# A change to a kernel

A Trainium2 kernel in Tile. Each change is traced through the code before it is run; then its result is given, and at the end why.

## The inputs

From the reference program:

~~~python
D_MODEL = 1024
BATCH = 1
SEQ = 128
DEPTH = 2
DEC_BATCH = 1
DEC_SEQ = 1024
PAST_LEN = 128
GRID_W = 64
N_MIXERS = 2
N_LRU_LAYERS = (DEPTH + 1) // 2
N_SG_LAYERS = DEPTH // 2
LRU_WIDTH = (4 * D_MODEL // 3) // 128 * 128
LRU_HEADS = LRU_WIDTH // 128
LRU_BLOCK = LRU_WIDTH // LRU_HEADS
LRU_C = 8.0
CONV_W = 4
CHUNK = 128
SG_WIDTH = 2 * D_MODEL
SG_GROUPS = 8
SG_GROUP_DIM = SG_WIDTH // SG_GROUPS
N_EXPERTS = 16
EC_FACTOR = 2
EXPERT_FF = D_MODEL
RMS_EPS = 1e-6
POS_BASE = 10000.0
kernel_name = 'hybrid_rglru_sgmlp_ec_diffusion_step'
~~~

The reference program's inputs, by name, type and shape:

~~~text
x_prompt: float32 [1, 128, 1024]
x_sample: float32 [1, 1024, 1024]
state_lru: float32 [1, 1, 2, 1280]
c: float32 [1, 1024]
c_ctx: float32 [1024]
norm1_g: float32 [2, 1024]
norm2_g: float32 [2, 1024]
w_mod: float32 [2, 1024, 6144]
b_mod: float32 [2, 6144]
lru_w_in: float32 [1, 1024, 2560]
lru_conv_w: float32 [1, 4, 1280]
lru_conv_b: float32 [1, 1280]
lru_w_a: float32 [1, 2, 10, 128, 128]
lru_b_a: float32 [1, 2, 1280]
lru_w_x: float32 [1, 2, 10, 128, 128]
lru_b_x: float32 [1, 2, 1280]
lru_lam: float32 [1, 2, 1280]
lru_w_out: float32 [1, 1280, 1024]
sg_w_in: float32 [1, 1024, 4096]
sg_norm_g: float32 [1, 2048]
sg_w_s: float32 [1, 8, 128, 128]
sg_b_s: float32 [1, 8, 128]
sg_w_out: float32 [1, 2048, 1024]
moe_router: float32 [2, 1024, 16]
moe_w_gate: float32 [2, 16, 1024, 1024]
moe_w_up: float32 [2, 16, 1024, 1024]
moe_w_down: float32 [2, 16, 1024, 1024]
final_norm_g: float32 [1024]
~~~

## The kernel

This version passes the check below. Parts that the changes do not touch are left out, as marked.

~~~python
import math
from contextlib import ExitStack
import concourse.bass as bass
import concourse.tile as tile
from concourse import mybir
from concourse._compat import with_exitstack
F32 = mybir.dt.float32
F32R = mybir.dt.float32r
BF = mybir.dt.bfloat16
I32 = mybir.dt.int32
AF = mybir.ActivationFunctionType
OP = mybir.AluOpType
AX = mybir.AxisListType
PSUM = bass.MemoryType.PSUM
DRAM = bass.MemoryType.DRAM
D = 1024
NS = 1024
NP = 128
P = 128
KD = D // P
DEPTH = 2
LW = 1280
NH = LW // P
SGW = 2048
SGG = 8
NE = 16
# ... lines 27 to 29 left out
NCH = 9
W = 1158
WP = W // 3
PCOL = 1027
# ... lines 34 to 44 left out
):
    nc = tc.nc
    V, A, PE, G, SP = nc.vector, nc.scalar, nc.tensor, nc.gpsimd, nc.sync
    def pool_of(es, name, bufs=1, space=None):
        kw = {} if space is None else {"space": space}
        return es.enter_context(tc.tile_pool(name=name, bufs=bufs, reuse_waits="tile", **kw))
    cp = ctx.enter_context(tc.tile_pool(name="cp", bufs=1))
    sm = ctx.enter_context(tc.tile_pool(name="sm", bufs=2))
    dp = ctx.enter_context(tc.tile_pool(name="dp", bufs=1, space=DRAM))
# ... lines 54 to 60 stand in the diff
    mt_d = dp.tile([NCH, P, NK * P], F32, name="mt_d")
    y_d = dp.tile([NS + NP, 512], F32, name="y_d")
    cond = cp.tile([P, KD, 2], F32, name="cond")
    A.dma_start(cond[:, :, 0], c_ctx.rearrange("(p k) -> p k", k=KD))
    A.dma_start(cond[:, :, 1], c.rearrange("o (p k) -> (o p) k", k=KD))
    ident = cp.tile([P, P], F32, name="ident")
    A.dma_start(ident, k_ident)
    sc = cp.tile([P, KD, 32], F32, name="sc")
    V.memset(sc, 0.0)
    A.activation(sc[:, :, 0:2], cond, AF.Silu)
    before = cp.tile([P, P], BF, name="before")
    slot1 = cp.tile([P, P], BF, name="slot1")
    ones = cp.tile([P, P], BF, name="ones")
    V.memset(ones, 1.0)
# ... lines 75 to 80 stand in the diff
        s = sm.tile([P, NCH], F32, tag="rs_s", name="rss" + name)[:, :width]
        A.activation(s, v, AF.Sqrt)
        return v, s
    def rstd_end(out, v, s, width, name):
        r = sm.tile([P, NCH], F32, tag="rs_r", name="rsr" + name)[:, :width]
        V.reciprocal(r, s)
        t = sm.tile([P, NCH], F32, tag="rs_t", name="rst" + name)[:, :width]
        V.tensor_mul(t, r, r)
        V.tensor_mul(t, t, v)
        V.tensor_scalar(t, t, -0.5, 1.5, op0=OP.mult, op1=OP.add)
        V.tensor_mul(out, r, t)
    def split(raw, hi, lo):
        A.copy(hi, raw)
        V.tensor_sub(lo, raw, hi)
# ... lines 95 to 103 stand in the diff
            self.ps = None
        def load(self, k):
            wt = self.wt[k] = self.wpool.tile([P, self.width], F32, tag="wm", name=f"wm{self.id}_{k}",
# ... lines 107 to 169 stand in the diff
        return 1 if ch < 8 else 0
# ... lines 171 to 181 stand in the diff
            self.xnp = carry.tile([P, D], F32, tag="xnp", name=f"xnp{l}")
# ... lines 183 to 189 stand in the diff
            for n in range(2):
                cs = slice(512 * n, 512 * (n + 1))
                V.tensor_mul(t[:, cs], yps[n], self.g1[m][:, cs])
            V.tensor_add(xt, xt, t)
            G.dma_start(x_d[rows(ch), :], xt)
            ss = sm.tile([P, 1], F32, tag="ss", name=f"pss{l}_{ch}")
            A.activation(t, xt, AF.Square, accum_out=ss)
            r = sm.tile([P, 1], F32, tag="rstd", name=f"prstd{l}_{ch}")
            rstd_end(r, *rstd_var(ss, D, 1, f"p{l}_{ch}"), 1, f"p{l}_{ch}")
            xn = self.xn[ch] = self.xnp if ch == 8 else t
            V.tensor_scalar_mul(xn, xt, r)
            if ch < 8:
                G.dma_start(xn_d[rows(ch), :], xn)
        def turn(self, ch):
            l, m, xn = self.l, conds(ch), self.xn.pop(ch)
            s, sh = NORM[l, 2]
            hT = self.hT[ch] = self.pool.tile([P, KD, P], F32, tag="hT", name=f"hT{l}_{ch}")
# ... lines 207 to 213 stand in the diff
        def logits(self, ch):
            l, hT = self.l, self.hT.pop(ch)
            pl = self.ps.tile([P, P], F32, tag="misc", name=f"pl{l}_{ch}", bufs=1)
            for h in range(2):
                for q in range(4):
                    PE.matmul(pl[32 * q:32 * q + 32, :], self.rt[:, 4 * h + q, :], hT[:, 4 * h + q, :],
# ... lines 220 to 222 left out
            pz = self.ps.tile([P, NE], F32, tag="misc", name=f"pz{l}_{ch}", bufs=1)
# ... lines 224 to 242 left out
        V.tensor_reduce(mx, e, axis=AX.X, op=OP.add)
        V.reciprocal(mx, mx)
        V.tensor_tensor(af[:, n0:n1], e, mx[:, :, None].to_broadcast([P, n, NE]), op=OP.mult)
    class Route:
        def __init__(self, l, lg, keep, pool, pspool):
            self.l, self.lg, self.ps = l, lg, pspool
            self.af = keep.tile([P, NCH, NE], F32, name=f"af{l}")
            self.posm = keep.tile([P, 8, NE], F32, name=f"posm{l}")
            self.info = keep.tile([P, 8, NE, 5], BF, name=f"info{l}")
            def small(name, shape, dt=F32):
                return pool.tile(shape, dt, tag="rt_" + name, name=f"{name}{l}", bufs=1)
            self.ex = small("ex", [P, 8, NE])
            self.cands = [small(f"cand{i}", [P, 4, NE]) for i in range(2)]
            self.mask = small("mask", [P, 3, 8, NE], BF)
            self.ge = small("ge", [P, 2, 8, NE], BF)
            self.run = small("run", [P, 9, 2, NE], BF)
            self.need = small("need", [P, NE])
            self.t0 = small("t0", [P, 8, NE])
            self.t1 = small("t1", [P, 8, NE])
# ... lines 262 to 273 left out
                ps = self.ps.tile([P, 3, NE], F32, tag="misc", name=f"cnt{self.l}_{r}", bufs=1)
# ... lines 275 to 279 left out
        def finish(self):
# ... lines 281 to 287 left out
            pp = self.ps.tile([P, 2, 8, NE], F32, tag="tr", name=f"pre{l}")
            PE.matmul(pp, before, ge, start=True, stop=False)
            PE.matmul(pp, ones, run[:, 0:8].rearrange("p c t e -> p t c e"), start=False, stop=True)
            pc = self.ps.tile([P, NE], F32, tag="misc", name=f"cgt{l}", bufs=1)
# ... lines 292 to 304 left out
            V.tensor_copy(info[:, :, :, 3], t0)
            V.tensor_tensor(t0, t0, info[:, :, :, 3], op=OP.subtract)
            V.tensor_copy(info[:, :, :, 4], t0)
# ... lines 308 to 315 stand in the diff
        eh = ExitStack()
# ... lines 317 to 327 stand in the diff
            SP.dma_start(t, win[:, :, kind * LW + P * h:kind * LW + P * (h + 1)])
            raw[kind, h] = t
        def split_w(kind, h):
            r = raw.pop((kind, h))
            wh = wp.tile([P, KD, P], F32R, tag="whi", name=f"wh{kind}_{h}", bufs=2)
            wl = wp.tile([P, KD, P], F32R, tag="wlo", name=f"wl{kind}_{h}", bufs=2)
            split(r, wh, wl)
            ready[kind, h] = wh, wl
        def load_g(h):
            g = graw[h] = wp.tile([P, 4, P], F32, tag="graw", name=f"gr{h}", bufs=1)
            for d in range(2):
                SP.dma_start(g[:, 2 * d], lru_w_a[0, d, h])
                SP.dma_start(g[:, 2 * d + 1], lru_w_x[0, d, h])
        def split_g(h):
            gh = wp.tile([P, 4, P], F32R, tag="ghi", name=f"gh{h}", bufs=1)
            gl = wp.tile([P, 4, P], F32R, tag="glo", name=f"gl{h}", bufs=1)
            split(graw.pop(h), gh, gl)
            return gh, gl
# ... lines 346 to 424 stand in the diff
        lam = par[:, 90:110]
        q = [pp.tile([P, 20], F32, name=f"sp_{i}") for i in range(4)]
        A.activation(q[0], lam, AF.Abs)
        A.activation(q[0], q[0], AF.Exp, scale=-1.0)
# ... lines 429 to 436 left out
        V.tensor_mul(q[2], q[2], q[0])
        V.tensor_scalar(q[3], lam, -1.0, 0.0, op0=OP.mult, op1=OP.max)
        V.tensor_add(q[2], q[2], q[3])
# ... lines 440 to 462 stand in the diff
            wh, wl = ready.pop((kind, h))
            ps = h3(f"pj{kind}_{h}")
            def one(i, k):
                cs = slice(WP * i, WP * (i + 1))
                PE.matmul(ps[:, i, 0:WP], wh[:, k], hi[:, k, cs], start=(k == 0), stop=False)
                PE.matmul(ps[:, i, 0:WP], wh[:, k], lo[:, k, cs], start=False, stop=False)
                PE.matmul(ps[:, i, 0:WP], wl[:, k], hi[:, k, cs], start=False, stop=(k == KD - 1))
# ... lines 470 to 482 left out
        def tmp(tag, name, bufs=1, dt=F32):
            return tp.tile([P, W], dt, tag=tag, name=name, bufs=bufs)
        def conv(h, ps):
# ... lines 486 to 494 left out
            xh = tmp("xh", f"xh{h}", dt=F32R)
            xl = tmp("xl", f"xl{h}", dt=F32R)
            split(xc, xh, xl)
            return xc, xh, xl
        def ri(h, d, j, xh, xl, gh, gl):
            ps = h3(f"ri{h}_{d}_{j}")
            for i in range(3):
                cs = slice(WP * i, WP * (i + 1))
                o = ps[:, i, 0:WP]
                PE.matmul(o, gh[:, 2 * d + j], xh[:, cs], start=True, stop=False)
                PE.matmul(o, gh[:, 2 * d + j], xl[:, cs], start=False, stop=False)
                PE.matmul(o, gl[:, 2 * d + j], xh[:, cs], start=False, stop=True)
# ... lines 507 to 513 stand in the diff
                V.tensor_tensor_scan(*ops, init, op0=OP.mult, op1=OP.add)
            G.tensor_copy(fin[:, n:n + 1], hv[:, NS + NP - 1:NS + NP] if d == 0 else hv[:, NS:NS + 1])
        def gate_out(h, hv, gt):
            V.tensor_add(hv[0][:, 0:NS + NP], hv[0][:, 0:NS + NP], hv[1][:, 0:NS + NP])
            V.tensor_mul(hv[0][:, 0:NS], hv[0][:, 0:NS], gt[:, 0:NS])
            V.tensor_mul(hv[0][:, NS:NS + NP], hv[0][:, NS:NS + NP], gt[:, PCOL:PCOL + NP])
            G.dma_start(hg_d[h], hv[0][:, 0:NS + NP])
# ... lines 521 to 534 stand in the diff
        xb = conv(0, ps)
        gg = split_g(0)
        load_w(0, 1)
        load_g(1)
        last = None
        for h in range(NH):
            more = h + 1 < NH
            xc, xh, xl = xb
# ... lines 543 to 547 left out
            gt = tmp("gt", f"gt{h}", 2)
# ... lines 549 to 551 left out
            ti, tr, tau, pr_, pi_ = {}, {}, {}, {}, {}
# ... lines 553 to 599 left out
            hv = [tmp("ae", f"hv{h}_0", 2)]
            scan(h, 0, hv[0], tau[0], ti[0])
            V.scalar_tensor_tensor(ae[1], ae[1], 1.0, sq[1], op0=OP.add, op1=OP.mult)
            V.tensor_mul(ti[1], ti[1], ae[1])
            def last(h=h, hv=hv, a=tau[1], u=ti[1], gt=gt):
                hv.append(tmp("ae", f"hv{h}_1", 2))
                scan(h, 1, hv[1], a, u)
# ... lines 607 to 622 stand in the diff
        eo = ExitStack()
        op_ = pool_of(eo, "l0o", 2)
        ps3 = pool_of(eo, "l0ps3", 2, PSUM)
        who = op_.tile([P, NH, D], F32R, name="who", bufs=1)
        wlo = op_.tile([P, NH, D], F32R, name="wlo", bufs=1)
# ... lines 628 to 632 left out
        def load_wo(h):
            wor[h] = op_.tile([P, D], F32, tag="wor", name=f"wor{h}", bufs=3)
            SP.dma_start(wor[h], lru_w_out[0, rows(h)])
        def split_hg(ch):
            hh = op_.tile([P, NH, P], F32R, tag="hgh", name=f"hgh{ch}")
            hl = op_.tile([P, NH, P], F32R, tag="hgo", name=f"hgo{ch}")
            split(hgs.pop(ch), hh, hl)
            return hh, hl
# ... lines 641 to 649 stand in the diff
        def mod_load():
# ... lines 651 to 672 stand in the diff
            PE.matmul(yps[:, n], hh[:, h], who[:, h, cs], start=(h == 0), stop=False)
            PE.matmul(yps[:, n], hh[:, h], wlo[:, h, cs], start=False, stop=False)
            PE.matmul(yps[:, n], hl[:, h], who[:, h, cs], start=False, stop=(h == NH - 1))
        def y_of(ch):
            return ps3.tile([P, 2, 512], F32, tag="y", name=f"y0_{ch}")
        for ch in range(8):
# ... lines 679 to 691 left out
            else:
# ... lines 693 to 700 left out
                if ch + 2 < NCH:
                    load_hg(ch + 2)
                post.fetch(ch)
                for h in range(5, NH):
                    ymm(ch, hh, hl, yps, 1, h)
# ... lines 706 to 718 stand in the diff
        work = [lambda n=n, h=h: ymm(8, hh, hl, yps, n, h) for n in range(2) for h in range(NH)]
        for f in work[:7]:
            f()
        post.turn(7)
        for f in work[7:11]:
            f()
        post.logits(7)
        route = Route(0, post.lg, carry, op_, ps3)
# ... lines 727 to 747 stand in the diff
    def sgu_mixer(carry_of):
        NT = NS + NP
        es = ExitStack()
        kp = pool_of(es, "l1k")
        wsh = kp.tile([P, SGG, P], F32R, name="wsh")
        wsl = kp.tile([P, SGG, P], F32R, name="wsl")
        bs = kp.tile([P, SGG], F32, name="bs")
        vss = kp.tile([P, NCH, 4], F32, name="vss")
        vr = kp.tile([P, NCH], F32, name="vr")
        eh = ExitStack()
        hp = pool_of(eh, "l1h")
        hi = hp.tile([P, KD, NT], F32R, name="h1_hi")
        lo = hp.tile([P, KD, NT], F32R, name="h1_lo")
# ... lines 761 to 767 stand in the diff
            for q in range(2):
                r = raw[i, q] = wp.tile([P, 4, 512], F32, tag="wr", name=f"sgr{i}_{q}", bufs=2)
                SP.dma_start(r, win[:, 4 * q:4 * q + 4, 512 * blocks[i]:512 * (blocks[i] + 1)])
        def split_w(i, q):
            th = wp.tile([P, 4, 512], F32R, tag="wh", name=f"sgh{i}_{q}", bufs=4)
            tl = wp.tile([P, 4, 512], F32R, tag="wl", name=f"sgl{i}_{q}", bufs=4)
            split(raw.pop((i, q)), th, tl)
# ... lines 775 to 783 left out
            ps = ps1.tile([P, 4, P], F32, tag="tr", name=f"wsT{h}")
# ... lines 785 to 788 left out
        ps = ps1.tile([P, SGG], F32, tag="tr", name="bsT")
# ... lines 790 to 793 left out
        def fetch(ch):
            xs[ch] = tp.tile([P, D], F32, tag="xt", name=f"x1_{ch}", bufs=4)
            SP.dma_start(xs[ch], x_d[rows(ch), :])
        def norm(ch):
            xt = xs[ch]
            ss = sm.tile([P, 1], F32, tag="ss", name=f"ss1_{ch}")
            j = tp.tile([P, D], F32, tag="hnt", name=f"sq1_{ch}", bufs=2)
            A.activation(j, xt, AF.Square, accum_out=ss)
            r = sm.tile([P, 1], F32, tag="rstd", name=f"rstd1_{ch}")
            rstd_end(r, *rstd_var(ss, D, 1, f"1_{ch}"), 1, f"1_{ch}")
            V.tensor_scalar_mul(xt, xt, r)
        def turn(ch):
            xt, m = xs.pop(ch), conds(ch)
            tmp = tp.tile([P, KD, P], F32, tag="hnt", name=f"hnt1_{ch}", bufs=2)
# ... lines 808 to 814 stand in the diff
            split(tmp, hi[:, :, rows(ch)], lo[:, :, rows(ch)])
        def uv(i, ch):
            b, cs = blocks[i], rows(ch)
            ps = ps1.tile([P, 512], F32, tag="uv", name=f"uv{b}_{ch}", bufs=4)
            for k in range(KD):
                th, tl = ready[i, k // 4]
                PE.matmul(ps, hi[:, k, cs], th[:, k % 4], start=(k == 0), stop=False)
# ... lines 822 to 829 left out
        for ch in (8, 0, 1, 2):
# ... lines 831 to 840 left out
        for ch in range(8):
# ... lines 842 to 849 left out
        for i in range(1, 8):
# ... lines 851 to 857 left out
            if i == 4:
                ss = sm.tile([P, NCH], F32, tag="vss", name="vsum")
# ... lines 860 to 862 left out
        carry = carry_of(1)
        eo = ExitStack()
        op_ = pool_of(eo, "l1o", 2)
        ps3 = pool_of(eo, "l1ps3", 2, PSUM)
# ... lines 867 to 887 left out
        def prep_v(ch, half):
            v = vs[ch]
            for q in (half,):
                cs = slice(D * q, D * (q + 1))
# ... lines 892 to 896 left out
        def sv(ch, g):
            u, (vh, vl) = us[ch], vhl[ch, g // 4]
            cu = slice(256 * g, 256 * (g + 1))
            cs = slice(256 * (g % 4), 256 * (g % 4 + 1))
# ... lines 901 to 910 left out
        def back(ch, q):
            mt, mh, ml = prod[ch]
            pt = ps3.tile([P, 4, P], F32, tag="tr", name=f"mt{ch}_{q}")
# ... lines 914 to 961 left out
            back(0, q)
        for ch in range(NCH):
            first(ch)
# ... lines 965 to 971 stand in the diff
            SP.dma_start(mt, mt_d[ch])
        def load_y(ch):
            t = ye[ch] = op_.tile([P, 512], F32, tag="ye", name=f"yf{ch}")
            SP.dma_start(t, y_d[rows(ch), :])
        def split_m(ch):
            mh = op_.tile([P, NK, P], F32R, tag="mh", name=f"mhb{ch}")
            ml = op_.tile([P, NK, P], F32R, tag="ml", name=f"mlb{ch}")
# ... lines 979 to 989 left out
        for ch in range(8):
# ... lines 991 to 1016 left out
        post.turn(7)
        for f in work[9:13]:
            f()
        post.logits(7)
# ... lines 1021 to 1041 stand in the diff
    def moe(l, post, route, carry):
        es = ExitStack()
        lg, xnp, af, posm, info = post.lg, post.xnp, route.af, route.posm, route.info
        rp = pool_of(es, f"moer{l}")
# ... lines 1046 to 1052 stand in the diff
        gs = rp.tile([P, NE], F32, name=f"gs{l}")
        raws, ws, xg, evac = {}, {}, {}, {}
        S, H, sg, oT = {}, {}, {}, {}
        NPAIR = 12 * NE
        def load(i, parts=1):
            if i >= 3 * NE:
                return
# ... lines 1060 to 1066 stand in the diff
            for q in range(parts):
                SP.dma_start(t[:, :, n * q:n * (q + 1)], src[:, :, n * q:n * (q + 1)])
        def block(n, b):
            i, j = divmod(n, 4)
            return raws[i][:, :, P * (2 * j + b):P * (2 * j + b + 1)]
        def split_hi(n, b):
            if n < NPAIR:
                hi = wp.tile([P, KD, P], F32R, tag="whi", name=f"whi{l}_{n}_{b}", bufs=7)
                A.copy(hi, block(n, b))
                ws[n, b] = [hi]
        def split_lo(n, b):
            if n < NPAIR:
                lo = wp.tile([P, KD, P], F32R, tag="wlo", name=f"wlo{l}_{n}_{b}", bufs=6)
# ... lines 1080 to 1089 left out
        def slots_b(e, ohs):
# ... lines 1091 to 1093 left out
            s = sm.tile([P, 5], F32, tag="sls", name=f"sls{l}_{e}")
            V.tensor_copy(s, ps[:, 0:5])
            V.scalar_tensor_tensor(idxs[:, e:e + 1], s[:, 1:2], 128.0, s[:, 0:1], op0=OP.mult, op1=OP.add)
            V.tensor_reduce(gs[:, e:e + 1], s[:, 2:5], axis=AX.X, op=OP.add)
            xg[e] = tp.tile([P, D], F32, tag="xg", name=f"xg{l}_{e}")
            G.indirect_dma_start(out=xg[e], out_offset=None, in_=xn_d[:, :],
                                 in_offset=bass.IndirectOffsetOnAxis(ap=idxs[:, e:e + 1], axis=0))
# ... lines 1101 to 1107 stand in the diff
            V.tensor_copy(tmp[:, :, P:], pt[:, :, CAPP * e:CAPP * (e + 1)])
            for k in range(KD):
                A.activation(tmp[:, k, 0:P], ps[:, k], AF.Identity, bias=sh2[:, 1, k:k + 1], scale=s2[:, 1, k:k + 1])
            return tmp
        def tokens_c(e, tmp):
# ... lines 1113 to 1121 left out
        gt = rq.tile([P, NE, P], BF, name=f"gt{l}")
# ... lines 1123 to 1132 left out
        pr = psw.tile([P, 512], F32, tag="sl", name=f"rank{l}")
# ... lines 1134 to 1137 left out
        V.tensor_scalar_add(rk, pr[:, 0:NE], 1.0)
        oh = rq.tile([P, NE, CAPP], F32R, name=f"ohp{l}")
        V.tensor_tensor(oh, rk[:, :, None].to_broadcast([P, NE, CAPP]),
                        slot1[:, None, 0:CAPP].to_broadcast([P, NE, CAPP]), op=OP.is_equal)
        og = rq.tile([P, NE, CAPP], F32, name=f"og{l}")
# ... lines 1143 to 1149 stand in the diff
            PE.matmul(ps, xh[:, k], ohf, start=True, stop=False)
            PE.matmul(ps, xl[:, k], ohf, start=False, stop=True)
            A.activation(pt[:, k], ps, AF.Identity, bias=sh2[:, 0, k:k + 1], scale=s2[:, 0, k:k + 1])
        for h in range(2):
            ps = psw.tile([P, 512], F32, tag="sl", name=f"ogT{l}_{h}")[:, 0:P]
            PE.transpose(ps, og[:, 8 * h:8 * h + 8].rearrange("p e s -> p (e s)"), ident)
# ... lines 1156 to 1186 left out
                    sg[e] = tp.tile([P, KD, 144], F32, tag="tmp", name=f"sg{l}_{e}")
# ... lines 1188 to 1195 left out
                    oT[e] = carry.tile([P, KD, P], F32, tag="xnp", name=f"oT{l}_{e}")
# ... lines 1197 to 1200 left out
            ps = psw.tile([P, KD, P], F32, tag="tr", name=f"oTT{l}_{e}")
# ... lines 1202 to 1211 left out
            ps = psw.tile([P, KD, P], F32, tag="tr", name=f"pdT{l}_{h}")
# ... lines 1213 to 1218 left out
            ps = psw.tile([P, 2, 512], F32, tag="tr", name=f"yp{l}_{h}")
# ... lines 1220 to 1225 left out
        hold = {}
        for n in range(NPAIR):
            e, i = divmod(n, 12)
            rest = evacuate(n - 1) if n > 0 else None
            matmuls(n, range(6))
            split_lo(n + 2, 0)
# ... lines 1232 to 1237 stand in the diff
            more = e + 1 < NE
            if i == 0 and e > 0:
                hold["o"] = out_a(e - 1)
            if i == 1:
                if e > 0:
                    out_b(e - 1, hold.pop("o"))
                if more:
                    hold["s"] = slots_a(e + 1)
            if i == 2 and more:
                slots_b(e + 1, hold.pop("s"))
            if e == 8 and i == 4:
# ... lines 1249 to 1256 stand in the diff
                tokens_c(e + 1, hold.pop("t"))
        evacuate(NPAIR - 1)
        ps = out_a(NE - 1)
# ... lines 1260 to 1262 left out
    def finish():
        with ExitStack() as es:
# ... lines 1265 to 1268 left out
            xs, st = {}, {}
            def fetch(ch):
                xs[ch] = pool.tile([P, D], F32, tag="xt", name=f"fx{ch}", bufs=5)
# ... lines 1272 to 1274 left out
            for i in range(NCH + 1):
                if i < NCH:
                    ch = order[i]
                    ss = sm.tile([P, 1], F32, tag="ss", name=f"fss{ch}")
# ... lines 1279 to 1284 left out
                    r = sm.tile([P, 1], F32, tag="rstd", name=f"frstd{ch}")
# ... lines 1286 to 1290 left out
    for l, mixer in enumerate((lru_mixer, sgu_mixer)):
        ec = ExitStack()
        pools = {}
        def carry_of(l):
            pools[l] = ec.enter_context(tc.tile_pool(name=f"carry{l}", bufs=1, reuse_waits="tile", side="right"))
            return pools[l]
        post, route = mixer(carry_of)
# ... lines 1298 to 1305 left out
def _constants():
# ... lines 1307 to 1311 left out
    row = np.arange(16, dtype=f)[:, None] * freq
    col = np.arange(64, dtype=f)[:, None] * freq
    row = np.concatenate([np.sin(row), np.cos(row)], axis=1).astype(f)
    col = np.concatenate([np.sin(col), np.cos(col)], axis=1).astype(f)
# ... lines 1316 to 1327 left out
def kernel(**inputs):
# ... lines 1329 to 1336 left out
    for name in _INS + list(consts):
        a = _np.ascontiguousarray(inputs[name] if name in inputs else consts[name])
        arrays[f"in_{name}_dram"] = a
        args.append(nc.dram_tensor(f"in_{name}_dram", a.shape, _mybir.dt.from_np(a.dtype), kind="ExternalInput").ap())
    for i, (shape, dtype) in enumerate(_OUTS):
        dt = _mybir.dt.from_np(_np.dtype(dtype))
        args.append(nc.dram_tensor(f"out_{i}_dram", shape, dt, kind="ExternalOutput").ap())
# ... lines 1344 to 1347 left out
~~~

## The check

Each version is built for the chip and then run in the instruction-level simulator with its race detector on. The run must end, and the outputs must be finite and agree with the reference within bounds. A version can fail by a data race, a semaphore race, a deadlock, NaN or inf, wrong values, a read of memory that it has not written, or a refusal by the build. The simulator fills memory that was never written with NaN and refuses most reads of bytes that still belong to an earlier tile. Tile gives a tile its slot at its first write; tiles of one tag take their slots in the order in which the code first writes them, while other ready work may be reordered; a deadlock over slots is found when the kernel is built.

## Change 1, to the kernel above

~~~diff
--- before.py
+++ after.py
@@ -54,7 +54,7 @@
     ctx.enter_context(tc.manual_schedule())
     x_d = dp.tile([NS + NP, D], F32, name="x_d")
     xn_d = dp.tile([NS, D], F32, name="xn_d")
-    mod_d = dp.tile([DEPTH, 2, 6 * D], F32, name="mod_d")
+    mod_d = dp.tile([DEPTH, 2, D], F32, name="mod_d")
     hg_d = dp.tile([NH, P, NS + NP], F32, name="hg_d")
     uv_d = dp.tile([NS + NP, 2 * SGW], F32, name="uv_d")
     NK = SGW // P
@@ -75,6 +75,8 @@
     sel = cp.tile([P, NE], F32, name="sel")
     bits = cp.tile([P, 15, 3], I32, name="bits")
     tok_c = cp.tile([P, 8, 2], BF, name="tok_c")
+    NG, ST = 110, 142
+    par = cp.tile([P, 162], F32, name="par")
     def rstd_var(ss, n, width, name):
         v = sm.tile([P, NCH], F32, tag="rs_v", name="rsv" + name)[:, :width]
         V.tensor_scalar(v, ss, 1.0 / n, EPS, op0=OP.mult, op1=OP.add)
@@ -95,9 +97,9 @@
     NORM = {}
     modc = {}
     class Mod:
-        def __init__(self, l, c0, n, wpool, bufs, width=2048):
-            self.width = width
+        def __init__(self, l, c0, n, wpool, bufs, psum, width=2048):
             self.l, self.c0, self.n, self.wpool, self.bufs = l, c0, n, wpool, bufs
+            self.psum, self.width = psum, width
             self.id = f"{l}_{c0 // D}"
             self.src = w_mod[l].rearrange("(p k) n -> p k n", k=KD)
             self.wt = {}
@@ -107,63 +109,68 @@
                                               bufs=self.bufs)[:, :self.n]
             SP.dma_start(wt, self.src[:, k, self.c0:self.c0 + self.n])
         def mul(self, k, groups=None):
+            if self.ps is None:
+                self.ps = self.psum(f"mod{self.id}")
+                self.b = sm.tile([P, 512], F32, tag="modb", name=f"modb{self.id}", bufs=1)
+                G.memset(self.b, 0.0)
+                for t in range(self.n // 512):
+                    c = self.c0 + 512 * t
+                    SP.dma_start(self.b[32 * t:32 * t + 2, :], b_mod[self.l:self.l + 1, c:c + 512].broadcast_to([2, 512]))
             wt = self.wt[k]
             for t in range(self.n // 512) if groups is None else groups:
                 PE.matmul(self.ps[32 * t:32 * t + 32, :], sc[:, k, :], wt[:, 512 * t:512 * (t + 1)],
                           start=(k == 0), stop=(k == KD - 1))
-        def store(self):
-            l, n = self.l, self.n // 16
-            ev = sm.tile([P, 512], F32, tag="modev", name=f"modev{self.id}", bufs=1)
-            A.copy(ev[:n], self.ps[:n])
+        def end(self):
+            n = self.n // 16
+            self.ev = self.b
+            V.tensor_add(self.ev[:n], self.ps[:n], self.b[:n])
             for t in range(self.n // 512):
                 c = self.c0 + 512 * t
-                G.dma_start(mod_d[l, :, c:c + 512], ev[32 * t:32 * t + 2, :])
-            self.todo = []
-            for a in range(self.c0 // D, (self.c0 + self.n) // D):
-                if a in (2, 5):
+                if c // D == 2:
+                    SP.dma_start(mod_d[self.l, :, c - 2 * D:c - 2 * D + 512], self.ev[32 * t:32 * t + 2, :])
+        def cols(self):
+            n, a0 = self.n // 16, self.c0 // D
+            pt = self.psum(f"modT{self.id}").rearrange("p (q r) -> p q r", q=4)
+            for q in range(4):
+                PE.transpose(pt[:, q, 0:n], self.ev[:n, P * q:P * (q + 1)], ident[:n, :n])
+            for a in range(a0, a0 + self.n // D):
+                if a == 2:
                     continue
-                t = modc[l, a] = cp.tile([P, 2, KD], F32, name=f"modc{l}_{a}")
-                cs = slice(D * a, D * (a + 1))
-                for m in range(2):
-                    G.dma_start(t[:, m], mod_d[l, m, cs].rearrange("(p k) -> p k", k=KD))
-                b = sm.tile([P, KD], F32, tag="modb", name=f"modb{l}_{a}")
-                G.dma_start(b, b_mod[l, cs].rearrange("(p k) -> p k", k=KD))
-                self.todo.append((t, b))
-        def bias(self):
-            for t, b in self.todo:
-                for m in range(2):
-                    V.tensor_add(t[:, m], t[:, m], b)
-    def norm_cols(l, i, gt):
+                t = modc[self.l, a] = cp.tile([P, 2, KD], F32, name=f"modc{self.l}_{a}")
+                for h in range(2):
+                    r = 32 * (2 * (a - a0) + h)
+                    V.tensor_copy(t[:, :, 4 * h:4 * h + 4], pt[:, :, r:r + 2].rearrange("p q m -> p m q"))
+    def norm_cols(l, i):
         a = 0 if i == 1 else 3
         s = cp.tile([P, 2, KD], F32, name=f"ns_{l}_{i}")
         for m in range(2):
-            V.scalar_tensor_tensor(s[:, m], modc[l, a + 1][:, m], 1.0, gt, op0=OP.add, op1=OP.mult)
+            V.scalar_tensor_tensor(s[:, m], modc[l, a + 1][:, m], 1.0, par[:, NG + 16 * (i - 1) + 8 * l:][:, :KD],
+                                   op0=OP.add, op1=OP.mult)
         NORM[l, i] = s, modc[l, a]
-    def norm_g(g, name):
-        gt = cp.tile([P, KD], F32, name=f"ng_{name}")
-        A.dma_start(gt, g.rearrange("(p k) -> p k", k=KD))
-        return gt
     def gate_rows(l, pool):
         out = []
-        b = pool.tile([P, D], F32, tag="yt", name=f"g1b{l}")
-        G.dma_start(b, bass.AP(tensor=b_mod.tensor, offset=b_mod.offset + l * 6 * D + 2 * D, ap=[[0, P], [1, D]]))
         for m in range(2):
             t = pool.tile([P, D], F32, tag=f"g1_{m}", name=f"g1_{l}_{m}", bufs=1)
-            G.dma_start(t, mod_d[l, m:m + 1, 2 * D:3 * D].broadcast_to([P, D]))
-            V.tensor_add(t, t, b)
+            SP.dma_start(t, mod_d[l, m:m + 1, :].broadcast_to([P, D]))
             out.append(t)
         return out
-    g2c = {}
-    def gate2_cols(l, pool, ps):
-        r = pool.tile([3 * KD, P], F32, tag="g2r", name=f"g2r{l}", bufs=1)
-        G.dma_start(r[0:2 * KD], mod_d[l, :, 5 * D:6 * D].rearrange("m (j p) -> m j p", p=P))
-        G.dma_start(r[2 * KD:3 * KD], b_mod[l, 5 * D:6 * D].rearrange("(j p) -> j p", p=P))
-        PE.transpose(ps, r, ident[:3 * KD, :3 * KD])
-        t = cp.tile([P, 3, KD], F32, name=f"g2c{l}")
-        V.tensor_copy(t.rearrange("p a b -> p (a b)"), ps)
-        for m in range(2):
-            V.tensor_add(t[:, m], t[:, m], t[:, 2])
-        g2c[l] = t
+    class Pos:
+        def __init__(self, pool, tag):
+            self.pick = pool.tile([16, NS], F32R, name="pick", bufs=1)
+            G.dma_start(self.pick, k_pick)
+            row = pool.tile([16, 512], F32, name="row", tag=tag, bufs=2)
+            SP.dma_start(row, k_row)
+            self.hi = pool.tile([16, 512], F32R, name="row_hi", bufs=1)
+            self.lo = pool.tile([16, 512], F32R, name="row_lo", bufs=1)
+            split(row, self.hi, self.lo)
+            self.col = pool.tile([P, 512], F32, name="col", bufs=1)
+            SP.dma_start(self.col, k_col)
+        def mul(self, ch, ps):
+            PE.matmul(ps, self.pick[:, rows(ch)], self.hi, start=True, stop=False)
+            PE.matmul(ps, self.pick[:, rows(ch)], self.lo, start=False, stop=True)
+        def add(self, xt, ps):
+            V.tensor_add(xt[:, 0:512], xt[:, 0:512], ps)
+            V.tensor_add(xt[:, 512:], xt[:, 512:], self.col)
     def rows(ch):
         return slice(ch * P, (ch + 1) * P)
     def conds(ch):
@@ -171,11 +178,11 @@
     def load_router(l, pool):
         rt = pool.tile([P, KD, 32], F32, name=f"rt{l}", bufs=1)
         G.memset(rt, 0.0)
-        G.dma_start(rt[:, :, 0:NE], moe_router[l].rearrange("(p k) e -> p k e", k=KD))
+        G.dma_start(rt[:, :, 0:NE], moe_router[l].rearrange("(k p) e -> p k e", p=P))
         return rt
     class Post:
-        def __init__(self, l, pool, pspool, carry):
-            self.l, self.pool, self.ps = l, pool, pspool
+        def __init__(self, l, pool, pspool, carry, pos=None):
+            self.l, self.pool, self.ps, self.pos = l, pool, pspool, pos
             self.g1 = gate_rows(l, pool)
             self.rt = load_router(l, pool)
             self.lg = carry.tile([P, NCH, NE], F32, name=f"lg{l}")
@@ -183,7 +190,14 @@
             self.xt, self.xn, self.hT = {}, {}, {}
         def fetch(self, ch):
             xt = self.xt[ch] = self.pool.tile([P, D], F32, tag="xt", name=f"pxt{self.l}_{ch}")
-            SP.dma_start(xt, x_d[rows(ch), :])
+            if self.pos is None:
+                SP.dma_start(xt, x_d[rows(ch), :])
+                return
+            SP.dma_start(xt, x_prompt[0] if ch == 8 else x_sample[0, rows(ch)])
+            if ch < 8:
+                ps = self.ps.tile([P, 4, P], F32, tag="tr", name=f"pos{ch}").rearrange("p a b -> p (a b)")
+                self.pos.mul(ch, ps)
+                self.pos.add(xt, ps)
         def residual(self, ch, yps):
             l, m, xt = self.l, conds(ch), self.xt.pop(ch)
             t = self.pool.tile([P, D], F32, tag="yt", name=f"pyt{l}_{ch}")
@@ -207,7 +221,7 @@
             for h in range(2):
                 ps = self.ps.tile([P, 4, P], F32, tag="tr", name=f"ptr{l}_{ch}_{h}")
                 for k in range(4):
-                    PE.transpose(ps[:, k], xn[:, 4 * h + k::KD], ident)
+                    PE.transpose(ps[:, k], xn[:, P * (4 * h + k):P * (4 * h + k + 1)], ident)
                 for k in range(4):
                     j = 4 * h + k
                     A.activation(hT[:, j], ps[:, k], AF.Identity, bias=sh[:, m, j:j + 1], scale=s[:, m, j:j + 1])
@@ -308,8 +322,6 @@
     def lru_mixer(carry_of):
         es = ExitStack()
         kp = pool_of(es, "l0k")
-        par = kp.tile([P, 110], F32, name="par")
-        st = kp.tile([P, 20], F32, name="st")
         fin = kp.tile([P, 20], F32, name="fin")
         sp4 = kp.tile([P, 20], F32, name="sp4")
         sp8n = kp.tile([P, 20], F32, name="sp8n")
@@ -317,11 +329,8 @@
         hp = pool_of(eh, "l0h")
         hi = hp.tile([P, KD, W], F32R, name="hn_hi")
         lo = hp.tile([P, KD, W], F32R, name="hn_lo")
-        for t in (hi, lo):
-            for a in (NS, NS + 3 + NP):
-                G.memset(t[:, :, a:a + 3].bitcast(F32), 0.0)
         wp = pool_of(eh, "l0w")
-        win = lru_w_in[0].rearrange("(p k) n -> p k n", k=KD)
+        win = lru_w_in[0].rearrange("(k p) n -> p k n", p=P)
         raw, ready, graw = {}, {}, {}
         def load_w(kind, h):
             t = wp.tile([P, KD, P], F32, tag="wraw", name=f"win{kind}_{h}", bufs=2)
@@ -346,79 +355,63 @@
         e1 = ExitStack()
         pp = pool_of(e1, "l0p")
         ps1 = pool_of(e1, "l0ps1", 1, PSUM)
-        mod0 = Mod(0, 0, 2 * D, wp, 2)
-        mod0.ps = ps1.tile([P, 512], F32, name="mod0")
+        pos = Pos(pp, "hnt")
+        mod0 = Mod(0, 0, 2 * D, wp, 2, lambda name: ps1.tile([P, 512], F32, tag="mod", name=name))
+        hT = pp.tile([P, KD, NS + NP], F32, name="hT0")
         xs = {}
         def fetch_x(ch):
-            xs[ch] = pp.tile([P, D], F32, tag="xt", name=f"x{ch}", bufs=3)
+            xs[ch] = pp.tile([P, D], F32, tag="xt", name=f"x{ch}", bufs=5)
             SP.dma_start(xs[ch], x_prompt[0] if ch == 8 else x_sample[0, rows(ch)])
-        row16 = pp.tile([16, 512], F32, name="row16")
-        SP.dma_start(row16, k_row)
-        pick = pp.tile([16, NS], F32, name="pick")
-        SP.dma_start(pick, k_pick)
-        col = pp.tile([P, 512], F32, name="col")
-        SP.dma_start(col, k_col)
-        for ch in range(3):
+        for ch in range(5):
             fetch_x(ch)
-        pr = pp.tile([110, P], F32, name="pr")
-        A.dma_start(pr[0:40], lru_conv_w[0].rearrange("k (h p) -> (k h) p", p=P))
-        A.dma_start(pr[40:50], lru_conv_b[0].rearrange("(h p) -> h p", p=P))
-        A.dma_start(pr[50:70], lru_b_a[0].rearrange("d (h p) -> (d h) p", p=P))
-        A.dma_start(pr[70:90], lru_b_x[0].rearrange("d (h p) -> (d h) p", p=P))
-        A.dma_start(pr[90:110], lru_lam[0].rearrange("d (h p) -> (d h) p", p=P))
-        sr = pp.tile([20, P], F32, name="sr")
-        A.dma_start(sr, state_lru[0, 0].rearrange("d (h p) -> (d h) p", p=P))
-        cf = [pp.tile([P, P], F32, tag="cf", name=f"cf{i}", bufs=2) for i in range(2)]
+        pr = [pp.tile([P, P], F32, name=f"pr{i}") for i in range(2)]
+        for i, a, b, src in (
+            (0, 0, 40, lru_conv_w[0].rearrange("k (h p) -> (k h) p", p=P)),
+            (0, 40, 50, lru_conv_b[0].rearrange("(h p) -> h p", p=P)),
+            (0, 50, 70, lru_b_a[0].rearrange("d (h p) -> (d h) p", p=P)),
+            (0, 70, 90, lru_b_x[0].rearrange("d (h p) -> (d h) p", p=P)),
+            (0, 90, 110, lru_lam[0].rearrange("d (h p) -> (d h) p", p=P)),
+            (1, 0, 16, norm1_g.rearrange("l (k p) -> (l k) p", p=P)),
+            (1, 16, 32, norm2_g.rearrange("l (k p) -> (l k) p", p=P)),
+            (1, 32, 52, state_lru[0, 0].rearrange("d (h p) -> (d h) p", p=P)),
+        ):
+            A.dma_start(pr[i][a:b], src)
+        cf = [pp.tile([P, P], F32, name=f"cf{i}") for i in range(2)]
         A.dma_start(cf[0], k_before)
         A.dma_start(cf[1], k_slot)
         A.dma_start(sel, k_sel)
         A.dma_start(bits, k_bits)
         tokf = pp.tile([P, 8, 2], F32, name="tokf")
         A.dma_start(tokf, k_tok)
-        ng = {(l, i): norm_g(g[l], f"{l}_{i}") for l in range(DEPTH) for i, g in ((1, norm1_g), (2, norm2_g))}
-        hT = pp.tile([P, KD, NS + NP], F32, name="hT0")
-        stats = {}
-        def enter(ch):
-            xt = xs[ch]
-            if ch < 8:
-                pe = ps1.tile([P, 512], F32, tag="pos", name=f"pos{ch}", bufs=2)
-                PE.matmul(pe, pick[:, rows(ch)], row16, start=True, stop=True)
-                V.tensor_add(xt[:, 0:512], xt[:, 0:512], pe)
-                V.tensor_add(xt[:, 512:], xt[:, 512:], col)
-            G.dma_start(x_d[rows(ch), :], xt)
-            xn = pp.tile([P, D], F32, tag="xn", name=f"xn0_{ch}", bufs=2)
-            ss = sm.tile([P, 1], F32, tag="ss", name=f"ss0_{ch}")
-            A.activation(xn, xt, AF.Square, accum_out=ss)
-            stats[ch] = xn, *rstd_var(ss, D, 1, f"0_{ch}")
-        def turned(ch):
-            xn, v, s = stats.pop(ch)
-            r = sm.tile([P, 1], F32, tag="rstd", name=f"rstd0_{ch}")
-            rstd_end(r, v, s, 1, f"0_{ch}")
-            V.tensor_scalar_mul(xn, xs.pop(ch), r)
-            ps = ps1.tile([P, KD, P], F32, tag="tr", name=f"tr0_{ch}", bufs=2)
-            for k in range(KD):
-                PE.transpose(ps[:, k], xn[:, k::KD], ident)
-            A.copy(hT[:, :, rows(ch)], ps)
-        for ch in range(NCH + 1):
-            if ch < NCH:
-                enter(ch)
-            if ch > 0:
-                turned(ch - 1)
-                if ch + 2 < NCH:
-                    fetch_x(ch + 2)
-        for k in range(KD):
-            mod0.load(k)
-            mod0.mul(k)
+        ssx = sm.tile([P, NCH], F32, tag="ssx", name="ssx", bufs=1)
+        rx = sm.tile([P, NCH], F32, tag="rx", name="rx", bufs=1)
+        junk = pp.tile([P, W], F32, tag="hnt", name="junk", bufs=2)[:, :D]
+        for g in range(3):
+            cs = slice(3 * g, 3 * g + 3)
+            for ch in range(3 * g, 3 * g + 3):
+                if ch < 8:
+                    pe = ps1.tile([P, 512], F32, tag="pos", name=f"pos{ch}", bufs=2)
+                    pos.mul(ch, pe)
+                    pos.add(xs[ch], pe)
+                A.activation(junk, xs[ch], AF.Square, accum_out=ssx[:, ch:ch + 1])
+            rstd_end(rx[:, cs], *rstd_var(ssx[:, cs], D, 3, f"0_{g}"), 3, f"0_{g}")
+            for ch in range(3 * g, 3 * g + 3):
+                xt = xs.pop(ch)
+                V.tensor_scalar_mul(xt, xt, rx[:, ch:ch + 1])
+                ps = ps1.tile([P, KD, P], F32, tag="tr", name=f"tr0_{ch}", bufs=2)
+                for k in range(KD):
+                    PE.transpose(ps[:, k], xt[:, P * k:P * (k + 1)], ident)
+                A.copy(hT[:, :, rows(ch)], ps)
+                if ch + 5 < NCH:
+                    fetch_x(ch + 5)
+            if g == 1:
+                for k in range(2):
+                    mod0.load(k)
         load_w(1, 0)
-        load_w(0, 0)
-        load_g(0)
-        mod0.store()
-        pt = ps1.tile([P, 110], F32, tag="pos", name="prT", bufs=2)
-        PE.transpose(pt, pr, ident[:110, :110])
-        V.tensor_copy(par, pt)
-        pt = ps1.tile([P, 20], F32, tag="pos", name="stT", bufs=2)
-        PE.transpose(pt, sr, ident[:20, :20])
-        V.tensor_copy(st, pt)
+        for i, a, n in ((0, 0, 110), (1, 110, 52)):
+            pt = ps1.tile([P, 512], F32, tag="pos", name=f"prT{i}", bufs=2)[:, :n]
+            PE.transpose(pt, pr[i][:n], ident[:n, :n])
+            V.tensor_copy(par[:, a:a + n], pt)
         V.tensor_copy(before, cf[0])
         V.tensor_copy(slot1, cf[1])
         V.tensor_copy(tok_c, tokf)
@@ -440,23 +433,35 @@
         V.tensor_scalar_mul(sp4, q[2], 4.0)
         V.tensor_scalar_mul(sp8n, q[2], -8.0)
         split_w(1, 0)
-        mod0.bias()
-        norm_cols(0, 1, ng[0, 1])
+        for k in range(KD):
+            mod0.mul(k)
+            if k + 2 < KD:
+                mod0.load(k + 2)
+        load_w(0, 0)
+        load_g(0)
+        mod0.end()
+        mod0.cols()
+        norm_cols(0, 1)
         s1, sh1 = NORM[0, 1]
         for k in range(KD):
-            tmp = pp.tile([P, NS + NP], F32, tag="hnt", name=f"hnt{k}", bufs=2)
-            for a, b, o, m in ((0, NS, 0, 1), (NS, NS + NP, PCOL, 0)):
+            tmp = pp.tile([P, W], F32, tag="hnt", name=f"hnt{k}", bufs=2)
+            for a in (NS, NS + 3 + NP):
+                G.memset(tmp[:, a:a + 3], 0.0)
+            for c, a, n, m in ((0, 0, NS, 1), (NS, PCOL, NP, 0)):
                 f = dict(bias=sh1[:, m, k:k + 1], scale=s1[:, m, k:k + 1])
-                A.activation(hi[:, k, o:o + b - a], hT[:, k, a:b], AF.Identity, **f)
-                V.tensor_scalar(tmp[:, a:b], hT[:, k, a:b], f["scale"], f["bias"], op0=OP.mult, op1=OP.add)
-                V.tensor_sub(lo[:, k, o:o + b - a], tmp[:, a:b], hi[:, k, o:o + b - a])
+                src = hT[:, k, c:c + n]
+                if k % 2:
+                    A.activation(tmp[:, a:a + n], src, AF.Identity, **f)
+                else:
+                    V.tensor_scalar(tmp[:, a:a + n], src, f["scale"], f["bias"], op0=OP.mult, op1=OP.add)
+            A.copy(hi[:, k], tmp)
+            V.tensor_sub(lo[:, k], tmp, hi[:, k])
         e1.close()
         tp = pool_of(eh, "l0t")
         e2 = ExitStack()
         ps2 = pool_of(e2, "l0ps2", 1, PSUM)
-        mods = [Mod(0, 2 * D, 2 * D, wp, 2), Mod(0, 4 * D, D, wp, 2)]
-        for i, m in enumerate(mods):
-            m.ps = ps2.tile([P, 512], F32, name=f"modps0_{i}")
+        mods = [Mod(0, c0, n, wp, 2, lambda name: ps2.tile([P, 512], F32, tag="mod", name=name, bufs=2))
+                for c0, n in ((2 * D, 2 * D), (4 * D, D))]
         def h3(name):
             return ps2.tile([P, 3, 512], F32, tag="h3", name=name, bufs=2)
         def proj(kind, h, fill=()):
@@ -507,7 +512,7 @@
             return ps
         def scan(h, d, hv, a, u):
             n = 10 * d + h
-            for c0, c1, o, init in ((0, NS, 0, st[:, n:n + 1]), (PCOL, PCOL + NP, NS, 0.0)):
+            for c0, c1, o, init in ((0, NS, 0, par[:, ST + n:ST + n + 1]), (PCOL, PCOL + NP, NS, 0.0)):
                 ops = [hv[:, o:o + c1 - c0], a[:, c0:c1], u[:, c0:c1]]
                 if d == 1:
                     ops = [x[:, ::-1] for x in ops]
@@ -521,14 +526,18 @@
         queue = [(m, k) for m in mods for k in range(KD)]
         for i in range(2):
             queue[i][0].load(queue[i][1])
+        ended = []
         def mod_step():
+            if ended:
+                ended.pop().cols()
             if queue:
                 m, k = queue.pop(0)
                 m.mul(k)
                 if len(queue) > 1:
                     queue[1][0].load(queue[1][1])
                 if k == KD - 1:
-                    m.store()
+                    m.end()
+                    ended.append(m)
         ps = proj(1, 0)
         split_w(0, 0)
         load_w(1, 1)
@@ -607,16 +616,14 @@
                 gate_out(h, hv, gt)
             if h == NH - 1:
                 last()
-        while queue:
+        while queue or ended:
             mod_step()
-        ft = ps2.tile([P, 512], F32, name="finT", tag="modps0_0")[:20, :P]
+        ft = ps2.tile([P, 512], F32, name="finT", tag="mod", bufs=2)[:20, :P]
         PE.transpose(ft, fin, ident)
         fo = sm.tile([20, P], F32, tag="fo", name="fo", bufs=1)
         V.tensor_copy(fo, ft)
         G.dma_start(new_state[0, 0].rearrange("d (h p) -> (d h) p", p=P), fo)
-        for m in mods:
-            m.bias()
-        norm_cols(0, 2, ng[0, 2])
+        norm_cols(0, 2)
         e2.close()
         eh.close()
         carry = carry_of(0)
@@ -641,9 +648,11 @@
         for h in range(3):
             load_wo(h)
         load_hg(0)
-        post = Post(0, op_, ps3, carry)
-        mods = [Mod(1, 0, 2 * D, op_, 3), Mod(1, 2 * D, 2 * D, op_, 3)]
-        late = [Mod(0, 5 * D, D, op_, 3), Mod(1, 4 * D, D, op_, 3)]
+        post = Post(0, op_, ps3, carry, Pos(op_, "yt"))
+        def modp(name):
+            return ps3.tile([P, 512], F32, tag="modp", name=name, bufs=1)
+        mods = [Mod(1, 0, 2 * D, op_, 2, modp), Mod(1, 2 * D, 2 * D, op_, 2, modp)]
+        late = [Mod(0, 5 * D, D, op_, 2, modp), Mod(1, 4 * D, D, op_, 2, modp)]
         nxt = split_hg(0)
         loads = [(m, k) for m in mods + late for k in range(KD)]
         queue = [(m, k) for m in mods for k in range(KD)]
@@ -651,22 +660,18 @@
             if loads:
                 m, k = loads.pop(0)
                 m.load(k)
-        def mod_mul(m, k, groups=None):
-            if m.ps is None:
-                m.ps = ps3.tile([P, 512], F32, tag="modp", name=f"modps{m.id}", bufs=1)
-            m.mul(k, groups)
-        def mod_end(m):
-            m.store()
-            pend.append(m)
+        ended = []
         def mod_step():
+            if ended:
+                ended.pop().cols()
             if queue:
                 m, k = queue.pop(0)
-                mod_mul(m, k)
+                m.mul(k)
                 mod_load()
                 if k == KD - 1:
-                    mod_end(m)
-        pend = []
-        for _ in range(3):
+                    m.end()
+                    ended.append(m)
+        for _ in range(2):
             mod_load()
         def ymm(ch, hh, hl, yps, n, h):
             cs = slice(512 * n, 512 * (n + 1))
@@ -706,13 +711,9 @@
                 mod_step()
                 post.logits(ch - 1)
             post.residual(ch, (yps[:, 0], yps[:, 1]))
-            while pend:
-                pend.pop(0).bias()
-        while queue:
+        while queue or ended:
             mod_step()
-        while pend:
-            pend.pop(0).bias()
-        norm_cols(1, 1, ng[1, 1])
+        norm_cols(1, 1)
         post.fetch(8)
         hh, hl = nxt
         yps = y_of(8)
@@ -727,21 +728,23 @@
         route.start()
         work = work[11:]
         def late_mul(m, k, t):
-            mod_mul(m, k, (t,))
+            if ended:
+                ended.pop().cols()
+            m.mul(k, (t,))
             if t == 1:
                 mod_load()
                 if k == KD - 1:
-                    mod_end(m)
+                    m.end()
+                    ended.append(m)
         work += [lambda m=m, k=k, t=t: late_mul(m, k, t) for m in late for k in range(KD) for t in range(2)]
         work.insert(10, lambda: post.residual(8, (yps[:, 0], yps[:, 1])))
         work.insert(20, lambda: post.turn(8))
         work.insert(22, lambda: post.logits(8))
         drive(work, route.rounds())
-        for m in pend:
-            m.bias()
-        norm_cols(1, 2, ng[1, 2])
+        for m in ended:
+            m.cols()
+        norm_cols(1, 2)
         route.finish()
-        gate2_cols(0, op_, ps3.tile([P, 3 * KD], F32, tag="misc", name="g2T0", bufs=1))
         eo.close()
         es.close()
         return post, route
@@ -761,7 +764,7 @@
         wp = pool_of(eh, "l1w")
         tp = pool_of(eh, "l1t")
         ps1 = pool_of(eh, "l1ps1", 2, PSUM)
-        win = sg_w_in[0].rearrange("(p k) n -> p k n", k=KD)
+        win = sg_w_in[0].rearrange("(k p) n -> p k n", p=P)
         blocks = (4, 5, 6, 7, 0, 1, 2, 3)
         raw, ready, xs = {}, {}, {}
         def load_w(i):
@@ -808,7 +811,7 @@
             for h in range(2):
                 ps = ps1.tile([P, 4, P], F32, tag="tr", name=f"tr1_{ch}_{h}")
                 for k in range(4):
-                    PE.transpose(ps[:, k], xt[:, 4 * h + k::KD], ident)
+                    PE.transpose(ps[:, k], xt[:, P * (4 * h + k):P * (4 * h + k + 1)], ident)
                 for k in range(4):
                     j = 4 * h + k
                     A.activation(tmp[:, j], ps[:, k], AF.Identity, bias=sh1[:, m, j:j + 1], scale=s1[:, m, j:j + 1])
@@ -965,7 +968,7 @@
         ea.close()
         pb = pool_of(eo, "l1b", 2)
         post = Post(1, pb, ps3, carry)
-        late = Mod(1, 5 * D, D, pb, 3, D)
+        late = Mod(1, 5 * D, D, pb, 3, lambda name: ps3.tile([P, 512], F32, tag="modp", name=name, bufs=1), D)
         ye, again = {}, {}
         def load_m(ch):
             mt = again[ch] = op_.tile([P, NK, P], F32, tag="mt", name=f"mtb{ch}")
@@ -1021,21 +1024,19 @@
         route = Route(1, post.lg, carry, pb, ps3)
         route.start()
         def late_mul(k, t):
-            if late.ps is None:
-                late.ps = ps3.tile([P, 512], F32, tag="modp", name="modps1_5", bufs=1)
             late.mul(k, (t,))
             if t == 1:
                 if k + 3 < KD:
                     late.load(k + 3)
                 if k == KD - 1:
-                    late.store()
+                    late.end()
         work = work[13:] + [lambda k=k, t=t: late_mul(k, t) for k in range(KD) for t in range(2)]
         work.insert(4, lambda: post.residual(8, (ye.pop(8), yps)))
         work.insert(14, lambda: post.turn(8))
         work.insert(16, lambda: post.logits(8))
         drive(work, route.rounds())
         route.finish()
-        gate2_cols(1, pb, ps3.tile([P, 3 * KD], F32, tag="misc", name="g2T1", bufs=1))
+        late.cols()
         eo.close()
         es.close()
         return post, route
@@ -1046,7 +1047,7 @@
         wp = pool_of(es, f"moew{l}")
         psw = pool_of(es, f"moeps{l}", 1, PSUM)
         s2, sh2 = NORM[l, 2]
-        g2 = g2c[l]
+        g2 = modc[l, 5]
         pt = rp.tile([P, KD, NE * CAPP], F32, name=f"pt{l}")
         ohg = rp.tile([P, 2, P], F32, name=f"ohg{l}")
         idxs = rp.tile([P, NE], I32, name=f"idx{l}")
@@ -1060,7 +1061,7 @@
             e, which = divmod(i, 3)
             t = raws[i] = wp.tile([P, KD, FF], F32, tag="raw", name=f"raw{l}_{i}", bufs=3)
             if which < 2:
-                src = (moe_w_gate, moe_w_up)[which][l, e].rearrange("(p k) f -> p k f", k=KD)
+                src = (moe_w_gate, moe_w_up)[which][l, e].rearrange("(k p) f -> p k f", p=P)
             else:
                 src = moe_w_down[l, e].rearrange("(j p) d -> p j d", p=P)
             n = FF // parts
@@ -1101,7 +1102,7 @@
         def tokens_a(e):
             ps = psw.tile([P, KD, P], F32, tag="tr", name=f"xgT{l}_{e}")
             for k in range(KD):
-                PE.transpose(ps[:, k], xg[e][:, k::KD], ident)
+                PE.transpose(ps[:, k], xg[e][:, P * k:P * (k + 1)], ident)
             return ps
         def tokens_b(e, ps):
             tmp = tp.tile([P, KD, 144], F32, tag="tmp", name=f"tmp{l}_{e}")
@@ -1143,7 +1144,7 @@
         V.tensor_tensor(og, oh.bitcast(F32), afp[:, :, None].to_broadcast([P, NE, CAPP]), op=OP.mult)
         xh = rq.tile([P, KD, P], F32R, name=f"xph{l}")
         xl = rq.tile([P, KD, P], F32R, name=f"xpl{l}")
-        split(xnp.rearrange("t (p k) -> t k p", k=KD), xh, xl)
+        split(xnp.rearrange("t (k p) -> t k p", p=P), xh, xl)
         for k in range(KD):
             ps = psw.tile([P, 2, 512], F32, tag="mm", name=f"ptp{l}_{k}", bufs=2)[:, 0, 0:NE * CAPP]
             ohf = oh.rearrange("p e s -> p (e s)")
@@ -1232,6 +1233,8 @@
             split_hi(n + 2, 1)
             if rest:
                 rest()
+            if i == 8 and e + 1 < NE:
+                hold["x"] = tokens_a(e + 1)
             matmuls(n, range(6, KD))
             split_lo(n + 2, 1)
             split_hi(n + 3, 0)
@@ -1249,8 +1252,6 @@
                 hold["p"] = prompt_a(0)
             if e == 8 and i == 5:
                 prompt_b(0, hold.pop("p"))
-            if more and i == 8:
-                hold["x"] = tokens_a(e + 1)
             if more and i == 9:
                 hold["t"] = tokens_b(e + 1, hold.pop("x"))
             if more and i == 10:
~~~

### Trace

1. Hunks in order.
- `mod_d` shrinks to [2,2,1024]; `par` moves to `cp` as [128,162].
- `Mod`: lazy `ps`, bias tile `b` (tag modb, bufs 1); `end`/`cols` replace `store`/`bias`.
- `norm_cols` reads `par`; `gate_rows` drops the bias add; `gate2_cols` is removed; new class `Pos` (F32R `pick`, `hi`, `lo`).
- Router, `win`, MoE weights, transposes: (p k) becomes (k p).
- `Post.fetch` rebuilds x for layer 0, with `pos{ch}` in PSUM tag tr.
- LRU prologue: `xt` bufs 5, `pr[0..1]`, `junk`, `ssx`, `rx`, PSUM tags mod/pos/tr; no `x_d` store.
- hi/lo are built from `tmp` [128,1158]; the pad memsets move there.
- ps2 tag mod, bufs 2; `ended` lists; l0o Mod bufs 3→2, `Pos(op_,"yt")`.
- l1 `late`; `g2 = modc[l,5]`; `tokens_a` moves earlier.

2. Does `end` see correct data? For n=2048, groups t=0..3 write `ps[32t:32t+32]`, separate quadrants of one bank, each with `start=(k == 0)`. The Trainium skill, PSUM — Partial Sum Buffer, states that groups in different quadrants of a bank are independent. `G.memset(self.b, 0.0)` covers all 128 partitions, then DMAs fill rows 32t, 32t+1. `end` adds rows [:128] for n=2048, or [:64] for n=1024, and all those `ps` rows are written because `sc` has 32 columns. There is one PSUM input. No unwritten byte is read.

3. `cols` index. `pt[:, q, r] = ev[r, 128q+p]`. With r = 32(2(a−a0)+h)+m, the feature is 512h+128q+p, so k = 4h+q. `t[:, m, 4h+q]` matches the (k p) layout. For a0=2, a=3 the rows are r=64 and 96, inside n=128. Each transpose overwrites its own columns of one bank, and nothing accumulates.

4. Layout agreement. Transposes, `win` (both), router, gate/up weights, `xnp` split and norm gains all use k·128+p. `sc` and `w_mod` both keep (p k) on the contraction, which is consistent. Old `g2c` was "(j p)", the same as `modc[l,5][:, m, j]`. `par` columns: 110+16(i−1)+8l gives 110, 118, 126, 134; state sits at 110+32=142=ST; 142+20=162. All agree.

5. `mod_d`. `c // D == 2` holds for c=2048 and 2560, giving columns 0:512 and 512:1024, with the bias already added. Layer 0 is written in the head loop before `Post(0)`; layer 1 in l0o before `Post(1)`. Both reads follow their writes.

6. Slot of modb (bufs 1). Can the next Mod's memset wait on a `cols` that is issued later? `mod_step` runs `ended.pop().cols()` before `m.mul(k)`, and `late_mul` does the same. `while queue or ended` drains the list before `late`. `for m in ended` closes `late[1]`. For modp (bufs 1) the sequence is ps, `end` (last read), `pt`, copies, next ps. ps1 tag mod follows the same sequence. No cycle appears. Last readers of `modc`: (0,3) and (0,4) precede `norm_cols(0, 2)`; (1,0) and (1,1) precede `norm_cols(1, 1)`; (1,4) precedes `norm_cols(1, 2)`.

7. wm slots in the prologue. `load(0)` and `load(1)` come after g=1 and wait on nothing. After that, `mul(k)` precedes `load(k+2)`. In l0o, two loads come first, then one load per mul: 16 queue muls load entries 2..17, and each entry i+2 takes the slot freed by mul i. In `late`, the load follows t=1. Progress holds.

8. xt slots (bufs 5). Chunks 0–4 are fetched first. g=0 frees 0, 1, 2 and fetches 5, 6, 7; g=1 at ch=3 fetches 8 (3+5<9); ch=4 gives 9, so no fetch. Each fetch follows the transposes of the chunk it replaces. `rstd_var` width 3 ≤ NCH.

9. Tag hnt (bufs 2): `row`, `junk`, then hnt0..7. `row` is dead after `split`; `junk` is dead after g=2. `tmp` coverage: 0:1024 data, 1024:1027 memset, 1027:1155 data, 1155:1158 memset, so all of W=1158 is written before `A.copy(hi[:, k], tmp)`. In l0o, `row` uses tag yt with bufs 2, which equals the pool default.

10. PSUM banks. ps1: mod 1 + pos 2 + tr 2×2 = 7. ps2: mod 2 + h3 2×3 = 8, the same count as before. ps3: `pos{ch}` is 2 KiB in tag tr, with no new tag: y 4, tr 2, misc 1, modp 1 = 8.

11. Removed `x_d` store. Layer 0 `fetch` no longer reads `x_d`, and `residual` writes every chunk before later readers. The use of `x_d` inside `moe` is in lines left out.

12. `G.dma_start(self.pick, k_pick)` into F32R. The Trainium skill, DMA: Bandwidth & Descriptors, says a float32r destination always casts and needs GpSimd; the queue is GpSimd. `pick`, `hi` and `lo` are all F32R with K=16 at partition 0.

13. SBUF, prologue, bytes per partition.
- l0h: 2×8×1158×4 = 74,112.
- l0w: wraw, whi, wlo 8,192 each; graw, ghi, glo 2,048 each; wm 16,384; total 47,104.
- New l0p: pick 4,096; hnt 9,280; row_hi, row_lo, col 6,144; hT 36,864; xt 20,480; pr and cf 2,048; small about 500; total about 79,400.
- Old l0p: xt 12,288; row16 2,048; pick 4,096; col 2,048; pr, sr, cf 2,048; hT 36,864; xn 8,192; hnt 9,216; small about 500; total about 77,300.
- Growth is about 2,100. `sm` trades modev for modb.
- New sum: 200,600, plus cp, sm and l0k about 8,100 (ident 512, sc 1,024, before/slot1/ones 768, par 648, modb 2,048, fo 512, fin/sp4/sp8n 288, small tags), about 208,700.

The Trainium skill, SBUF — State Buffer, gives about 208 KiB, 212,992 bytes. The margin is about 4,200 bytes; any tiles declared in the left-out lines are not counted.

14. SBUF, l0o. `Pos` adds 4,096+3×2,048 = 10,240; wm drops 8,192; g2r drops 512. Net growth is about 1,500 bytes. The total cannot be formed because lines are left out.

15. `tokens_a` at i=8. The tr slot (bufs 1) was last used by `out_a`, `prompt_a` and `prompt_b`, consumed at i=1, i=4 and i=5. `xg[e+1]` is gathered at i=2. The transposes sit between `matmuls(n, range(6))` and `range(6, KD)`, but they write the tr banks; the body of `matmuls` is left out. `e` and `i` are defined above the move.

16. SP queue. The bias DMAs wait on the G memset, and the `mod_d` DMAs wait on `end`. Both depend only on instructions written earlier, so SP stalls but does not cycle. The DMA writes after the memset are on a pool tile, and Tile orders them.

17. Weighing. No printed line yields a fault. The riskiest new access is the single modb and modp slot, shared by successive Mods; `ended.pop().cols()` ahead of `m.mul` closes it. The remaining exposure is a build refusal for SBUF space in the prologue or l0o. The forecast is a pass.

Verdict before the run: it passes the check (chance of passing: 72 in 100).

### Result

The version passed the check.

## Why change 1 passed

A near version read memory that it had not written, or went out of bounds:

~~~text
RuntimeError: Attempt to read data for sbuf tensor hnt2_477 (id: 79) accessed memory that's potentially conflicting with
  - hnt0_463 (line 447, id: 77)
~~~

From that version to this one:

~~~diff
--- before.py
+++ after.py
@@ -446,7 +446,6 @@
         for k in range(KD):
             tmp = pp.tile([P, W], F32, tag="hnt", name=f"hnt{k}", bufs=2)
-            if k < 2:
-                for a in (NS, NS + 3 + NP):
-                    G.memset(tmp[:, a:a + 3], 0.0)
+            for a in (NS, NS + 3 + NP):
+                G.memset(tmp[:, a:a + 3], 0.0)
             for c, a, n, m in ((0, 0, NS, 1), (NS, PCOL, NP, 0)):
                 f = dict(bias=sh1[:, m, k:k + 1], scale=s1[:, m, k:k + 1])
~~~

The weakest place was the new `tmp` tile of shape [P, W], tag hnt, bufs 2. `A.copy(hi[:, k], tmp)` and `V.tensor_sub(lo[:, k], tmp, hi[:, k])` read all 1158 columns, but the data writes cover only 0:1024 and 1027:1155. The six pad columns, 1024:1027 and 1155:1158, are filled by `G.memset(tmp[:, a:a + 3], 0.0)` on each of the eight trips.

The near version put that memset under `if k < 2`, counting on the zeros staying in the two slots. At k=2, `hnt2` takes the slot of `hnt0` and never writes its pads, so the full-width read meets bytes last written by `hnt0`. The message names exactly that pair, `hnt2_477` against `hnt0_463`. It does not name the reading instruction, which is likely the `A.copy`.

The deciding rule is the check's, shown by the message: the simulator refuses most reads through a tile of bytes that were not last written under its own name. In the kernel before the change, the pads were memset once in `hi` and `lo` themselves, and `tmp` [P, NS + NP] had no pad. On a chip the stale bytes would likely still be zeros, since no data write touches those columns (not run). The simulator pass settles nothing about the chip.

The trace in hindsight. Step 9 decided it: it listed the four ranges of `tmp` and found all 1158 columns written before `A.copy(hi[:, k], tmp)`. It did not state that the memset must run for every k, which is the point the near version shows. One line of step 6 is false as worded: what precedes each `norm_cols` call is the writing of those `modc` tiles in `cols`, not their last reading. `norm_cols` itself reads `modc[l, a + 1]`, and `NORM[l, i] = s, modc[l, a]` hands `modc[l, a]` on to later readers such as `Post.turn` and `moe`. The slip did not affect the verdict.

The pass settles the SBUF doubts of steps 13 and 14, the F32R DMA of step 12, and the modb/modp slot order of step 6. The final step ranked those slots above the pads.

Several steps rested on left-out lines: step 4 (use of `g2`), step 10 (ps3 tags), step 11 (`x_d` in `moe`), step 13 (cp and sm estimated) and step 15 (the `matmuls` body, and the tag tr tiles' readers).

To carry over. When a rotating tile (same tag, bufs 2) is read at full width but filled in pieces, check that every tile of the loop writes its pad columns itself. Zeros left in the slot by an earlier tile do not count as written.
